# A change to a kernel

A Trainium2 kernel in Tile. Each change is traced through the code before it is run; then its result is given, and at the end why.

## The reference

~~~python
import numpy as np
def setup_inputs():
    m, k, n = 4096, 4096, 4096
    return {
        "a": np.random.randn(m, k).astype(np.float32),
        "b": np.random.randn(k, n).astype(np.float32),
        "bias": np.random.randn(n).astype(np.float32),
    }
def reference(a: np.ndarray, b: np.ndarray, bias: np.ndarray) -> np.ndarray:
    return np.tanh(np.matmul(a, b) + bias)
import numpy as _np_drawn
_drawn = setup_inputs
def setup_inputs():
    _np_drawn.random.seed(43460892)
    return _drawn()
~~~

## The kernel

This version passes the check below.

~~~python
from contextlib import ExitStack
import concourse.bass as bass
import concourse.tile as tile
from concourse import mybir
from concourse._compat import with_exitstack
from concourse.bass import ds
P = 128
QP = 32
NB = 512
NCW = 2 * NB
T = 16
TB = 4
TP = T // 2
G = 2
WARM = 11
fp32 = mybir.dt.float32
fp16 = mybir.dt.float16
ADD = mybir.AluOpType.add
SUB = mybir.AluOpType.subtract
MUL = mybir.AluOpType.mult
TANH = mybir.ActivationFunctionType.Tanh
COPY = mybir.ActivationFunctionType.Copy
PRODUCTS = {
    0: ("m2", "s2", "b11"),
    2: ("m5", "s5", "b22"),
    4: ("m3", "a11", "d3"),
    5: ("m1", "s1", "d1"),
    6: ("m4", "a22", "d4"),
    8: ("m6", "s6", "e6"),
    10: ("m7", "s7", "e7"),
}
SLOTS = 7
QUADS = ("a11", "a12", "a21", "a22")
AQ1 = [f"{i}_{blk}" for blk in (2, 3) for i in ("d3", "d1", "d4", "e6")]
SPILL = (
    [f"e7_{blk}" for blk in range(4)],
    [f"{i}_1" for i in ("d3", "d1", "d4", "e6")],
)
LAND = [f"{i}_0" for i in ("d3", "d1", "d4", "e6")]
@with_exitstack
def kernel_body(
    ctx: ExitStack,
    tc: tile.TileContext,
    a: bass.AP,
    b: bass.AP,
    bias: bass.AP,
    out: bass.AP,
):
    nc = tc.nc
    M, K = a.shape
    K2, N = b.shape
    assert (M, K, K2, N) == (4096, 4096, 4096, 4096)
    NC = N // NCW
    NP = M // (2 * P)
    KQ = K // 4
    singles = ctx.enter_context(tc.tile_pool(name="singles", bufs=1))
    bops = ctx.enter_context(tc.tile_pool(name="bops", bufs=1))
    quads = ctx.enter_context(tc.tile_pool(name="quads", bufs=2))
    sums = ctx.enter_context(tc.tile_pool(name="sums", bufs=3))
    wide = ctx.enter_context(tc.tile_pool(name="wide", bufs=8))
    temps = ctx.enter_context(tc.tile_pool(name="temps", bufs=2))
    outs = ctx.enter_context(tc.tile_pool(name="outs", bufs=3))
    psum = ctx.enter_context(tc.tile_pool(name="psum", bufs=1, space=bass.MemoryType.PSUM))
    dram = ctx.enter_context(tc.tile_pool(name="dram", bufs=1, space=bass.MemoryType.DRAM))
    ctx.enter_context(tc.manual_schedule())
    def tt(out_, in0, in1, op):
        nc.vector.tensor_tensor(out=out_, in0=in0, in1=in1, op=op)
    zeros = singles.tile([P, NB], fp16, name="zeros")
    ident = singles.tile([P, P], fp16, name="ident")
    bias_bc = singles.tile([P, NCW], fp32, name="bias_bc")
    scratch = [dram.tile([P, 4, T, P], fp16, name=f"scratch_{i}") for i in range(NP)]
    def bank(n, s, what):
        two = items[n][2] is not None
        if what == "z":
            return banks[4 + 2 * (n % 2) + (s if two else 0)]
        return banks[(0 if what == "d" else 2) + (s if two else n % 2)]
    items = []
    for c in range(NC):
        order = list(range(NP)) if c % 2 == 0 else list(range(NP - 1, -1, -1))
        duo = tuple(order[:2])
        if c > 0:
            items += [(c, duo, 0, True), (c, duo, 1, True)]
        items += [(c, (i,), None, False) for i in order[2 if c else 2 * G:-2]]
        duo = tuple(reversed(order[-2:]))
        if c < NC - 1:
            items += [(c, duo, 0, False), (c, duo, 1, False)]
        else:
            items += [(c, (i,), None, False) for i in order[-2:]]
    early = {*range(2 * G + 1, NP - 2, 2), NP - 2, NP - 1}
    def again(n):
        return items[n][3]
    def stays(n):
        return n + 2 < len(items) and items[n + 2][3]
    def natural(n):
        c, pairs, part, _ = items[n]
        return not again(n) and (c == 0 or (c == 1 and pairs[0] not in early))
    def kept(n):
        c, pairs, part, _ = items[n]
        return natural(n) and (c == 1 or pairs[0] in early)
    nat, aset = {}, {}
    def load_nat(n, r):
        c, pairs, part, _ = items[n]
        for u in range(2):
            if part is None:
                if n == 0:
                    tl = bops.tile([P, 2, KQ], fp16, name="nat", tag=SPILL[1][2 * r + u])
                else:
                    tl = wide.tile([P, 2, KQ], fp16, name="nat", tag="wide")
                for q in (0, 2, 1, 3):
                    src = a[ds((2 * pairs[0] + r) * P + u * 2 * QP, 2 * QP), ds(q * KQ, KQ)]
                    nc.gpsimd.dma_start(
                        out=tl[ds(q * QP, QP), :, :],
                        in_=src.rearrange("(mb p) k -> p mb k", p=QP),
                    )
            else:
                tl = wide.tile([P, 4, 2, TP * QP], fp16, name="nat", tag="wide")
                for q in (0, 2, 1, 3):
                    for h in range(2):
                        k0 = q * KQ + h * T * QP + part * TP * QP
                        src = a[ds((2 * pairs[u] + r) * P, P), ds(k0, TP * QP)]
                        nc.gpsimd.dma_start(
                            out=tl[ds(q * QP, QP), :, h, :],
                            in_=src.rearrange("(mb p) k -> p mb k", p=QP),
                        )
            nat[n, r, u] = tl
    def quad(n, name):
        if name not in aset[n]:
            aset[n][name] = quads.tile([P, T, P], fp16, name=name, tag=name)
        return aset[n][name]
    def transpose(dst, src, h, t0):
        nt = src.shape[-1] // QP
        split = [(0, nt, "P mb (t x) -> P mb t x")]
        if h == 0 and t0 == 0:
            split = [(0, TB, "P mb (x t) -> P mb t x"), (TB, nt - TB, split[0][2])]
        for t, n, order in split:
            nc.vector.transpose(
                dst[:, ds(t, n), :].rearrange("P t (mb p) -> P mb t p", p=QP),
                src[:, :, ds(t * QP, n * QP)].rearrange(order, x=QP),
            )
    def turn(n, name, u):
        c, pairs, part, _ = items[n]
        r, h = int(name[1]) - 1, int(name[2]) - 1
        t0 = 0
        if part is None:
            src = nat[n, r, u][:, :, ds(h * T * QP, T * QP)]
            dst = quad(n, name)[:, :, ds(u * 2 * QP, 2 * QP)]
        else:
            t0 = part * TP
            src = nat[n, r, u][:, :, h, :]
            dst = quad(n, name)[:, ds(u * TP, TP), :]
        transpose(dst, src, h, t0)
    def stored(n, name):
        c, pairs, part, _ = items[n]
        i = QUADS.index(name)
        if part is None:
            return [(quad(n, name), scratch[pairs[0]][:, i, :, :])]
        return [
            (quad(n, name)[:, ds(s * TP, TP), :], scratch[p][:, i, ds(part * TP, TP), :])
            for s, p in enumerate(pairs)
        ]
    def keep(n, name):
        if kept(n):
            for here, there in stored(n, name):
                nc.sync.dma_start(out=there, in_=here)
    def fetch(n, name):
        for here, there in stored(n, name):
            nc.sync.dma_start(out=here, in_=there)
    def asum(n, name):
        s = aset[n]
        x, y = {
            "s2": ("a21", "a22"), "s5": ("a12", "a11"), "s1": ("a22", "a11"),
            "s6": ("a21", "a11"), "s7": ("a22", "a12"),
        }[name]
        over = {"s6": "a21", "s7": "a12"}.get(name)
        if over is None or stays(n):
            s[name] = sums.tile([P, T, P], fp16, name=name, tag="sum")
        else:
            s[name] = s[over]
        tt(s[name], s[x], s[y], SUB)
    bop, raw = {}, {}
    def new_bop(name, blk):
        bop[name, blk] = bops.tile([P, TB, NB], fp16, name=f"{name}_{blk}", tag=f"{name}_{blk}")
        return bop[name, blk]
    def load_b(dst, c, blk, h, j, t0=0, nt=TB):
        dx, dt = (1, QP) if h or blk else (TB, 1)
        off = b.offset + (h * T * QP + blk * TB * QP + t0 * dt) * N + c * NCW + j * NB
        if nt == 1:
            src = bass.AP(tensor=b.tensor, offset=off, ap=[[KQ * N, 4], [dx * N, QP], [1, NB]])
            nc.gpsimd.dma_start(out=dst[:, t0, :], in_=src)
            return
        for q in (0, 2, 1, 3):
            src = bass.AP(
                tensor=b.tensor, offset=off + q * KQ * N, ap=[[dx * N, QP], [dt * N, nt], [1, NB]]
            )
            nc.gpsimd.dma_start(out=dst[ds(q * QP, QP), ds(t0, nt), :], in_=src)
    def load_raw(name, c, blk):
        raw[name, blk] = wide.tile([P, TB, NB], fp16, name=name, tag="wide")
        load_b(raw[name, blk], c, blk, *((0, 1) if name == "b12" else (1, 0)))
    def load_op(name, c, blk):
        load_b(new_bop(name, blk), c, blk, *((0, 0) if name == "b11" else (1, 1)))
    def bsum(name, blk):
        x, y, op = {
            "d3": ("b12", "b22", ADD), "d1": ("b11", "b22", SUB), "d4": ("b11", "b21", ADD),
            "e6": ("b11", "b12", ADD), "e7": ("b21", "b22", ADD),
        }[name]
        x, y = (bop[i, blk] if (i, blk) in bop else raw[i, blk] for i in (x, y))
        tt(new_bop(name, blk), x, y, op)
    def load_bias(c):
        src = bias[ds(c * NCW, NCW)]
        nc.sync.dma_start(
            out=bias_bc, in_=bass.AP(tensor=src.tensor, offset=src.offset, ap=[[0, P], *src.ap])
        )
    state, asides = {}, {}
    def product(n, what, left, right):
        c, pairs, part, _ = items[n]
        for s, pair in enumerate(pairs):
            st = state.setdefault((n, s), {})
            where = {"m2": "z", "m5": "z", "m1": "z", "m7": "z", "m3": "c", "m4": "d", "m6": "v"}[what]
            st[where] = bank(n, s, where)
            ts_ = range(T) if part is None else range(TP)
            for i, t in enumerate(ts_):
                at = aset[n][left][:, t + s * TP, :]
                tb = t if part is None else part * TP + t
                bt = bop[right, tb // TB][:, tb % TB, :]
                nc.tensor.matmul(
                    st[where], at, bt,
                    start=what == "m2" and i == 0, stop=i == len(ts_) - 1,
                    skip_group_check=True,
                )
            after(n, s, what, st)
    def store(o, pair, r, c, j):
        nc.sync.dma_start(
            out=out[ds((2 * pair + r) * P, P), ds(c * NCW + j * NB, NB)], in_=o
        )
    def new_out():
        return outs.tile([P, NB], fp32, name="o", tag="o")
    def result(src, *where):
        o = new_out()
        nc.scalar.activation(o, src, TANH)
        store(o, *where)
    def after(n, s, what, st):
        c, pairs, part, _ = items[n]
        pair = pairs[s]
        first, last = part in (None, 0), part in (None, 1)
        if what == "m2":
            add21 = bias_bc[:, :NB] if first else asides[pair][0]
            add12 = bias_bc[:, NB:] if first else asides[pair][1]
            st["d"] = bank(n, s, "d")
            tt(st["d"], st["z"], add21, ADD)
            st["s"] = temps.tile([P, NB], fp32, name="s", tag="sc")
            tt(st["s"], st["z"], add12, SUB)
        elif what == "m5":
            st["c"] = bank(n, s, "c")
            tt(st["c"], st["z"], st["s"], SUB)
        elif what == "m3":
            if last:
                st["cs"] = temps.tile([P, NB], fp32, name="cs", tag="sc")
                nc.scalar.copy(st["cs"], st["c"])
                if not first:
                    tt(st["cs"], st["cs"], asides[pair][2], ADD)
                result(st["c"], pair, 0, c, 1)
            else:
                asides[pair] = [
                    tl[:, i]
                    for tl in (wide.tile([P, 2, NB], fp32, name="aside", tag="wide") for _ in range(2))
                    for i in range(2)
                ]
                nc.scalar.copy(asides[pair][1], st["c"])
        elif what == "m1":
            if last:
                st["v"] = bank(n, s, "v")
                tt(st["v"], st["cs"], st["z"], SUB)
            else:
                st["v"] = bank(n, s, "v")
                nc.scalar.activation(st["v"], st["z"], COPY, scale=-1.0)
        elif what == "m4":
            if last:
                st["ds"] = temps.tile([P, NB], fp32, name="ds", tag="ds")
                nc.scalar.copy(st["ds"], st["d"])
                if not first:
                    tt(st["ds"], st["ds"], asides[pair][3], ADD)
                result(st["d"], pair, 1, c, 0)
            else:
                nc.scalar.copy(asides[pair][0], st["d"])
        elif what == "m6":
            if last:
                result(st["v"], pair, 1, c, 1)
            else:
                nc.scalar.copy(asides[pair][2], st["v"])
        else:
            if last:
                o = new_out()
                tt(o, st["ds"], st["z"], SUB)
                nc.scalar.activation(o, o, TANH)
                store(o, pair, 0, c, 0)
            else:
                nc.scalar.activation(asides[pair][3], st["z"], COPY, scale=-1.0)
    work = {}
    def at_slot(slot, f, *args):
        work.setdefault(slot, []).append((f, args))
    def prepare(n):
        s0 = SLOTS * (n - 1)
        if again(n):
            at_slot(s0, lambda: aset[n].update((i, aset[n - 2][i]) for i in QUADS))
        elif natural(n):
            at_slot(s0 - 7, load_nat, n, 1)
            at_slot(s0 - 4, load_nat, n, 0)
            for name, at in (("a22", (0, 0)), ("a21", (2, 2)), ("a11", (3, 4)), ("a12", (5, 5))):
                for u in range(2):
                    at_slot(s0 + at[u], turn, n, name, u)
                at_slot(s0 + at[1], keep, n, name)
        else:
            for name, at in (("a22", 0), ("a21", 1), ("a11", 2), ("a12", 4)):
                at_slot(s0 + at, fetch, n, name)
        late = stays(n)
        at_slot(s0 + 4, asum, n, "s2")
        at_slot(s0 + 6, asum, n, "s5")
        at_slot(s0 + 9, asum, n, "s1")
        at_slot(s0 + (12 if late else 8), asum, n, "s6")
        at_slot(s0 + (15 if late else 13), asum, n, "s7")
    def change(c, part, n):
        s0 = SLOTS * n
        blks = (2 * part, 2 * part + 1)
        for i, blk in enumerate(blks):
            at_slot(s0 + 1, load_op, "b11", c, blk)
            at_slot(s0 + 3, load_op, "b22", c, blk)
            at_slot(s0 + (4 if part else -3), load_raw, "b12", c, blk)
            at_slot(s0 + (8 if part else -2), load_raw, "b21", c, blk)
            at_slot(s0 + 8 + i, bsum, "d3", blk)
            at_slot(s0 + 9 + i, bsum, "e6", blk)
            at_slot(s0 + 11 + i, bsum, "d1", blk)
            at_slot(s0 + 12 + i, bsum, "d4", blk)
            at_slot(s0 + 13 + i, bsum, "e7", blk)
    mb = {}
    def opening_b(names, blk, t0=0, nt=TB):
        for name in names:
            if t0 == 0:
                if name in ("b11", "b22"):
                    new_bop(name, blk)
                else:
                    raw[name, blk] = wide.tile([P, TB, NB], fp16, name=name, tag="wide")
            dst = bop[name, blk] if name in ("b11", "b22") else raw[name, blk]
            load_b(dst, 0, blk, int(name[1]) - 1, int(name[2]) - 1, t0, nt)
    def right(kt, j):
        h, t = divmod(kt, T)
        name = f"b{h + 1}{j + 1}"
        return (bop if h == j else raw)[name, t // TB][:, t % TB, :]
    def mm(m, j, kt, start=False, stop=False):
        h, t = divmod(kt, T)
        nc.tensor.matmul(
            mb[m % 4, j], aq[m, h][:, t, :], right(kt, j),
            start=start, stop=stop, skip_group_check=True,
        )
    def across(ms, k0, k1, fresh=False):
        for kt in range(k0, k1):
            for m in ms:
                for j in range(2):
                    mm(m, j, kt, fresh and kt == k0)
    def down(m, j, k0, k1, fresh=False, stop=False):
        for kt in range(k0, k1):
            mm(m, j, kt, fresh and kt == k0, stop and kt == k1 - 1)
    rows4 = [(m, j) for m in range(4) for j in range(2)]
    g0, g1 = range(4), range(4, 8)
    aq = {}
    for m in g0:
        for h in range(2):
            name = f"a{m % 2 + 1}{h + 1}"
            aq[m, h] = quads.tile([P, T, P], fp16, name=f"o{name}", tag=name)
    for i, (m, h) in enumerate((m, h) for m in g1 for h in range(2)):
        aq[m, h] = bops.tile([P, T, P], fp16, name="ao", tag=AQ1[i])
    spill = {}
    def new_spill(g):
        for i, tag in enumerate(SPILL[g]):
            tl = bops.tile([P, 2, NB], fp32, name="spill", tag=tag)
            for j in range(2):
                spill[4 * g + i, j] = tl[:, j]
    def put_aside(m, j):
        nc.scalar.copy(spill[m, j], mb[m % 4, j])
    def take_up(m, j, with_bias):
        if with_bias:
            tt(mb[m % 4, j], spill[m, j], bias_bc[:, ds(j * NB, NB)], ADD)
        else:
            nc.vector.tensor_copy(mb[m % 4, j], spill[m, j])
    landed = {}
    def land(key, m, k0, nk, tag, nrow=1):
        h, t0 = divmod(k0, T)
        pool = sums if tag == "sum" else bops
        tl = pool.tile([P, 4 * nrow, nk * QP], fp16, name="land", tag=tag)
        for q in (0, 2, 1, 3):
            src = a[ds(m * P, nrow * P), ds(q * KQ + h * T * QP + t0 * QP, nk * QP)]
            nc.gpsimd.dma_start(
                out=tl[ds(q * QP, QP)], in_=src.rearrange("(mb p) k -> p mb k", p=QP)
            )
        landed[key] = (tl, m, k0, nk)
    def turn_in(key, r=0):
        tl, m, k0, nk = landed[key]
        h, t0 = divmod(k0, T)
        transpose(aq[m + r, h][:, ds(t0, nk), :], tl[:, ds(4 * r, 4), :], h, t0)
    nc.vector.memset(zeros, 0.0)
    nc.vector.memset(ident, 1.0)
    def fill(n, w):
        ps = psum.tile([P, NB], fp32, name="warm", tag="ps_0")
        for i in range(n):
            nc.tensor.matmul(
                ps[:, ds(0, w)], zeros[:, :P], zeros[:, :w], start=i == 0, stop=i == n - 1
            )
    fill(WARM, NB)
    first = sums.tile([P, 4, 4, TB * QP], fp16, name="first", tag="sum")
    for m in g0:
        src = a[ds(m * P, P), :].rearrange("p (q k) -> p q k", q=4)[:, :, ds(0, TB * QP)]
        nc.gpsimd.dma_start(out=first[:, m], in_=src)
    nc.gpsimd.affine_select(
        out=ident, in_=ident, compare_op=mybir.AluOpType.is_equal, fill=0.0,
        base=0, pattern=[[-1, P]], channel_multiplier=1,
    )
    for t in range(TB):
        opening_b(("b11", "b12"), 0, t, 1)
    land("g1a0", 4, 0, TP, "sum", 2)
    land("g1a1", 6, 0, TP, "sum", 2)
    opening_b(("b11", "b12"), 1)
    for m in g0:
        land(("g0b", m), m, TB, T - TB, LAND[m])
    opening_b(("b11", "b12"), 2)
    opening_b(("b11", "b12"), 3)
    def turn_first(m, copy):
        tp = psum.tile([P, TB, P], fp16, name="tp", tag=f"ps_{4 + m}")
        for t in range(TB):
            nc.tensor.transpose(tp[:, t, :], first[:, m, :].rearrange("P q (x t) -> P t (q x)", t=TB)[:, t], ident)
        for t in range(0, TB, 2):
            copy(aq[m, 0][:, ds(t, 2), :], tp[:, ds(t, 2), :])
    def row(m):
        for j in range(2):
            i = 2 * m + j
            mb[m, j] = psum.tile([P, NB], fp32, name=f"ps_{i}", tag=f"ps_{i}")
        across((m,), 0, 1, True)
    new_spill(0)
    turn_first(0, nc.vector.tensor_copy)
    turn_first(1, nc.scalar.copy)
    row(0)
    turn_first(2, nc.vector.tensor_copy)
    row(1)
    turn_first(3, nc.scalar.copy)
    row(2)
    row(3)
    banks = [mb[i // 2, i % 2] for i in range(8)]
    for p in range(2):
        for r in range(2):
            turn_in(f"g1a{p}", r)
    across(g0, 1, 2)
    for m, j in rows4:
        down(m, j, 2, TB, stop=True)
        put_aside(m, j)
    land("g1b0", 4, TP, TP, "sum", 2)
    land("g1b1", 6, TP, TP, "sum", 2)
    new_spill(1)
    for m, j in rows4:
        down(4 + m, j, 0, TB, True)
    across(g1, TB, TP - 2)
    for m in g0:
        turn_in(("g0b", m))
    for m, j in rows4:
        down(4 + m, j, TP - 2, TP, stop=True)
        put_aside(4 + m, j)
        take_up(m, j, False)
    land(("g1c", 0), 4, T, T, "sum")
    for i in range(1, 4):
        land(("g1c", i), 4 + i, T, T, LAND[i - 1])
    for blk in range(4):
        opening_b(("b21", "b22"), blk)
    load_bias(0)
    land(("g0c", 0), 0, T, T, LAND[3])
    for m, j in rows4:
        down(m, j, TB, TP)
    across(g0, TP, T - 2)
    for p in range(2):
        for r in range(2):
            turn_in(f"g1b{p}", r)
    for m, j in rows4:
        down(m, j, T - 2, T, stop=True)
        put_aside(m, j)
        take_up(4 + m, j, True)
    rest = [outs, temps, outs, temps, outs, temps, temps]
    tags = ["o", "ds", "o", "ds", "o", "sc", "sc"]
    ended = [0]
    def end(m, j):
        i = ended[0] % len(rest)
        ended[0] += 1
        o = rest[i].tile([P, NB], fp32, name="o", tag=tags[i])
        nc.scalar.activation(o, mb[m % 4, j], TANH)
        store(o, m // 2, m % 2, 0, j)
    def second_visit(slot):
        if slot < -16:
            for m, j in rows4[2 * (slot + 20):][:2]:
                down(4 + m, j, TP, T)
        elif slot < -10:
            k0 = T + 2 * (slot + 16)
            across(g1, k0, k0 + 2)
        elif slot < -8:
            for m, j in rows4[4 * (slot + 10):][:4]:
                down(4 + m, j, 2 * T - TB, 2 * T, stop=True)
                end(4 + m, j)
                take_up(m, j, True)
        elif slot < 0:
            m, j = rows4[slot + 8]
            down(m, j, T, 2 * T, stop=True)
            end(m, j)
    for i in range(4):
        at_slot(-20 + i, turn_in, ("g1c", i))
        at_slot(-15 + i, turn_in, ("g0c", i))
    for i in range(1, 4):
        at_slot(-17, land, ("g0c", i), i, T, T, "sum")
    for slot, name, blk in (
        (-13, "d3", 0), (-12, "d1", 0), (-11, "d4", 0), (-11, "e6", 0), (-8, "e7", 0),
        (-8, "d3", 2), (-7, "d1", 2), (-6, "d4", 2), (-6, "e6", 2), (-5, "e7", 2),
        (-5, "d3", 3), (-4, "d1", 3), (-3, "d4", 3), (-2, "e6", 3), (-1, "e7", 3),
        (0, "d3", 1), (1, "d1", 1), (2, "d4", 1), (3, "e6", 1), (4, "e7", 1),
    ):
        at_slot(slot, bsum, name, blk)
    for n in range(len(items)):
        aset[n] = {}
        prepare(n)
    for c in range(1, NC):
        n = next(n for n in range(len(items)) if items[n][0] == c)
        change(c, 0, n - 2)
        change(c, 1, n - 1)
        at_slot(SLOTS * (n - 1) + 3, load_bias, c)
    for slot in range(-20, SLOTS * len(items) + 4):
        for f, args in work.get(slot, ()):
            f(*args)
        second_visit(slot)
        for pos, p in PRODUCTS.items():
            n, r = divmod(slot - pos, SLOTS)
            if r == 0 and 0 <= n < len(items):
                product(n, *p)
_INS = ['a', 'b', 'bias']
_OUTS = [((4096, 4096), 'float32')]
def kernel(**inputs):
    import numpy as _np
    import concourse.bacc as _bacc
    import concourse.tile as _tile
    from concourse import mybir as _mybir
    from concourse.bass_utils import run_bass_kernel_spmd as _run
    nc = _bacc.Bacc("TRN2", target_bir_lowering=False, num_devices=1)
    arrays, args = {}, []
    for name in _INS:
        a = _np.ascontiguousarray(inputs[name])
        if a.dtype.kind in "iu":
            a = a.astype(_np.int64)
        arrays[f"in_{name}_dram"] = a
        args.append(nc.dram_tensor(f"in_{name}_dram", a.shape, _mybir.dt.from_np(a.dtype), kind="ExternalInput").ap())
    for i, (shape, dtype) in enumerate(_OUTS):
        dt = _mybir.dt.from_np(_np.dtype(dtype))
        args.append(nc.dram_tensor(f"out_{i}_dram", shape, dt, kind="ExternalOutput").ap())
    with _tile.TileContext(nc) as tc:
        kernel_body(tc, *args)
    r = _run(nc, [arrays], core_ids=[0])
    got = tuple(r.results[0][f"out_{i}_dram"] for i in range(len(_OUTS)))
    return got[0]
~~~

## The check

Each version is built for the chip and then run in the instruction-level simulator with its race detector on. The run must end, and the outputs must be finite and agree with the reference within bounds. A version can fail by a data race, a semaphore race, a deadlock, NaN or inf, wrong values, a read of memory that it has not written, or a refusal by the build. The simulator fills memory that was never written with NaN and refuses most reads of bytes that still belong to an earlier tile. Tile gives a tile its slot at its first write; tiles of one tag take their slots in the order in which the code first writes them, while other ready work may be reordered; a deadlock over slots is found when the kernel is built. The race detector takes semaphore waits and drains, with what follows from them, as order. Queue order serves between TensorE's matmuls and transposes, except in the row-tile case below; on another engine it does not order a compute instruction's write after an earlier compute instruction's read, whatever the distance. It also counts as data races, when nothing orders them, two engines on one PSUM bank and 32-partition quadrant, reads included; two matmuls from different row tiles of one tiling mode into one bank and quadrant; and two Pool instructions in which different Q7 cores both read or both write the same 16 partitions, the cores being counted from each operand's start partition. A wait on an engine's compute instruction covers its earlier compute instructions. Most reads of SBUF or PSUM bytes last written under another tensor's name are refused, padding included.

## Change 1, to the kernel above

~~~diff
--- before.py
+++ after.py
@@ -31,7 +31,7 @@
 }
 SLOTS = 7
 QUADS = ("a11", "a12", "a21", "a22")
-AQ1 = [f"{i}_{blk}" for blk in (2, 3) for i in ("d3", "d1", "d4", "e6")]
+AQ1 = [[f"{i}_{blk}" for i in ("d3", "d1", "d4", "e6")] for blk in (2, 3)]
 SPILL = (
     [f"e7_{blk}" for blk in range(4)],
     [f"{i}_1" for i in ("d3", "d1", "d4", "e6")],
@@ -181,12 +181,12 @@
     def new_bop(name, blk):
         bop[name, blk] = bops.tile([P, TB, NB], fp16, name=f"{name}_{blk}", tag=f"{name}_{blk}")
         return bop[name, blk]
-    def load_b(dst, c, blk, h, j, t0=0, nt=TB):
+    def load_b(dst, c, blk, h, j, t0=0, nt=TB, one=None):
         dx, dt = (1, QP) if h or blk else (TB, 1)
         off = b.offset + (h * T * QP + blk * TB * QP + t0 * dt) * N + c * NCW + j * NB
         if nt == 1:
             src = bass.AP(tensor=b.tensor, offset=off, ap=[[KQ * N, 4], [dx * N, QP], [1, NB]])
-            nc.gpsimd.dma_start(out=dst[:, t0, :], in_=src)
+            (one or nc.gpsimd).dma_start(out=dst if one else dst[:, t0, :], in_=src)
             return
         for q in (0, 2, 1, 3):
             src = bass.AP(
@@ -305,7 +305,10 @@
         elif natural(n):
             at_slot(s0 - 7, load_nat, n, 1)
             at_slot(s0 - 4, load_nat, n, 0)
-            for name, at in (("a22", (0, 0)), ("a21", (2, 2)), ("a11", (3, 4)), ("a12", (5, 5))):
+            turns = (("a22", (0, 0)), ("a21", (2, 2)), ("a11", (3, 4)), ("a12", (5, 5)))
+            if n == 0:
+                turns = (("a21", (1, 1)), ("a22", (2, 2)), ("a11", (4, 4)), ("a12", (5, 5)))
+            for name, at in turns:
                 for u in range(2):
                     at_slot(s0 + at[u], turn, n, name, u)
                 at_slot(s0 + at[1], keep, n, name)
@@ -313,7 +316,7 @@
             for name, at in (("a22", 0), ("a21", 1), ("a11", 2), ("a12", 4)):
                 at_slot(s0 + at, fetch, n, name)
         late = stays(n)
-        at_slot(s0 + 4, asum, n, "s2")
+        at_slot(s0 + (4 if n else 3), asum, n, "s2")
         at_slot(s0 + 6, asum, n, "s5")
         at_slot(s0 + 9, asum, n, "s1")
         at_slot(s0 + (12 if late else 8), asum, n, "s6")
@@ -326,11 +329,12 @@
             at_slot(s0 + 3, load_op, "b22", c, blk)
             at_slot(s0 + (4 if part else -3), load_raw, "b12", c, blk)
             at_slot(s0 + (8 if part else -2), load_raw, "b21", c, blk)
-            at_slot(s0 + 8 + i, bsum, "d3", blk)
-            at_slot(s0 + 9 + i, bsum, "e6", blk)
-            at_slot(s0 + 11 + i, bsum, "d1", blk)
-            at_slot(s0 + 12 + i, bsum, "d4", blk)
-            at_slot(s0 + 13 + i, bsum, "e7", blk)
+            s1 = s0 + 2 * part + i
+            at_slot(s1 + 8, bsum, "d3", blk)
+            at_slot(s1 + 9, bsum, "e6", blk)
+            at_slot(s1 + 11, bsum, "d1", blk)
+            at_slot(s1 + 12, bsum, "d4", blk)
+            at_slot(s1 + 13, bsum, "e7", blk)
     mb = {}
     def opening_b(names, blk, t0=0, nt=TB):
         for name in names:
@@ -360,14 +364,17 @@
         for kt in range(k0, k1):
             mm(m, j, kt, fresh and kt == k0, stop and kt == k1 - 1)
     rows4 = [(m, j) for m in range(4) for j in range(2)]
+    swapped = [(m, j) for m in (1, 0, 3, 2) for j in range(2)]
+    H1 = (2, 0, 1, 3)
     g0, g1 = range(4), range(4, 8)
     aq = {}
     for m in g0:
         for h in range(2):
             name = f"a{m % 2 + 1}{h + 1}"
             aq[m, h] = quads.tile([P, T, P], fp16, name=f"o{name}", tag=name)
-    for i, (m, h) in enumerate((m, h) for m in g1 for h in range(2)):
-        aq[m, h] = bops.tile([P, T, P], fp16, name="ao", tag=AQ1[i])
+    for m in g1:
+        for h in range(2):
+            aq[m, h] = bops.tile([P, T, P], fp16, name="ao", tag=AQ1[h][m - 4])
     spill = {}
     def new_spill(g):
         for i, tag in enumerate(SPILL[g]):
@@ -376,11 +383,8 @@
                 spill[4 * g + i, j] = tl[:, j]
     def put_aside(m, j):
         nc.scalar.copy(spill[m, j], mb[m % 4, j])
-    def take_up(m, j, with_bias):
-        if with_bias:
-            tt(mb[m % 4, j], spill[m, j], bias_bc[:, ds(j * NB, NB)], ADD)
-        else:
-            nc.vector.tensor_copy(mb[m % 4, j], spill[m, j])
+    def add_bias(m, j, to):
+        tt(to, spill[m, j], bias_bc[:, ds(j * NB, NB)], ADD)
     landed = {}
     def land(key, m, k0, nk, tag, nrow=1):
         h, t0 = divmod(k0, T)
@@ -413,15 +417,26 @@
         out=ident, in_=ident, compare_op=mybir.AluOpType.is_equal, fill=0.0,
         base=0, pattern=[[-1, P]], channel_multiplier=1,
     )
-    for t in range(TB):
+    early_b = [bops.tile([P, 2, NB], fp32, name="early_b", tag=SPILL[1][t]) for t in range(2)]
+    new_bop("b11", 0)
+    raw["b12", 0] = wide.tile([P, TB, NB], fp16, name="b12", tag="wide")
+    for t in range(2):
+        for j in range(2):
+            load_b(early_b[t][:, j], 0, 0, 0, j, t, 1, nc.sync)
+    for t in range(2):
+        nc.vector.tensor_copy(bop["b11", 0][:, t], early_b[t][:, 0])
+        nc.scalar.copy(raw["b12", 0][:, t], early_b[t][:, 1])
+    for t in range(2, TB):
         opening_b(("b11", "b12"), 0, t, 1)
     land("g1a0", 4, 0, TP, "sum", 2)
     land("g1a1", 6, 0, TP, "sum", 2)
     opening_b(("b11", "b12"), 1)
-    for m in g0:
-        land(("g0b", m), m, TB, T - TB, LAND[m])
+    land("g0b", 0, TB, TB, LAND[0], 4)
     opening_b(("b11", "b12"), 2)
+    land("g0x0", 0, TP, TP, LAND[1], 2)
+    land("g0x1", 2, TP, TP, LAND[2], 2)
     opening_b(("b11", "b12"), 3)
+    land("g1x0", 4, TP, TP, LAND[3], 2)
     def turn_first(m, copy):
         tp = psum.tile([P, TB, P], fp16, name="tp", tag=f"ps_{4 + m}")
         for t in range(TB):
@@ -433,6 +448,10 @@
             i = 2 * m + j
             mb[m, j] = psum.tile([P, NB], fp32, name=f"ps_{i}", tag=f"ps_{i}")
         across((m,), 0, 1, True)
+    def turn_pairs(key):
+        for p in range(2):
+            for r in range(2):
+                turn_in(f"{key}{p}", r)
     new_spill(0)
     turn_first(0, nc.vector.tensor_copy)
     turn_first(1, nc.scalar.copy)
@@ -443,42 +462,38 @@
     row(2)
     row(3)
     banks = [mb[i // 2, i % 2] for i in range(8)]
-    for p in range(2):
-        for r in range(2):
-            turn_in(f"g1a{p}", r)
+    turn_pairs("g1a")
     across(g0, 1, 2)
     for m, j in rows4:
         down(m, j, 2, TB, stop=True)
         put_aside(m, j)
-    land("g1b0", 4, TP, TP, "sum", 2)
-    land("g1b1", 6, TP, TP, "sum", 2)
+    land("g1x1", 6, TP, TP, "sum", 2)
+    land(("g1c", 0), 4, T, T, "sum")
+    land(("g1c", 1), 5, T, T, "sum")
     new_spill(1)
     for m, j in rows4:
         down(4 + m, j, 0, TB, True)
     across(g1, TB, TP - 2)
     for m in g0:
-        turn_in(("g0b", m))
+        turn_in("g0b", m)
     for m, j in rows4:
         down(4 + m, j, TP - 2, TP, stop=True)
         put_aside(4 + m, j)
-        take_up(m, j, False)
-    land(("g1c", 0), 4, T, T, "sum")
-    for i in range(1, 4):
-        land(("g1c", i), 4 + i, T, T, LAND[i - 1])
-    for blk in range(4):
+        nc.vector.tensor_copy(mb[m, j], spill[m, j])
+    land(("g1c", 2), 6, T, T, LAND[0])
+    for m, j in rows4:
+        down(m, j, TB, TP)
+    turn_pairs("g0x")
+    land(("g1c", 3), 7, T, T, LAND[1])
+    for blk in H1:
         opening_b(("b21", "b22"), blk)
     load_bias(0)
-    land(("g0c", 0), 0, T, T, LAND[3])
-    for m, j in rows4:
-        down(m, j, TB, TP)
     across(g0, TP, T - 2)
-    for p in range(2):
-        for r in range(2):
-            turn_in(f"g1b{p}", r)
+    turn_pairs("g1x")
     for m, j in rows4:
         down(m, j, T - 2, T, stop=True)
         put_aside(m, j)
-        take_up(4 + m, j, True)
+        add_bias(4 + m, j, mb[m, j])
     rest = [outs, temps, outs, temps, outs, temps, temps]
     tags = ["o", "ds", "o", "ds", "o", "sc", "sc"]
     ended = [0]
@@ -493,27 +508,29 @@
             for m, j in rows4[2 * (slot + 20):][:2]:
                 down(4 + m, j, TP, T)
         elif slot < -10:
-            k0 = T + 2 * (slot + 16)
+            i = slot + 16
+            k0 = T + H1[i // 2] * TB + i % 2 * 2
             across(g1, k0, k0 + 2)
         elif slot < -8:
-            for m, j in rows4[4 * (slot + 10):][:4]:
+            for m, j in swapped[4 * (slot + 10):][:4]:
                 down(4 + m, j, 2 * T - TB, 2 * T, stop=True)
                 end(4 + m, j)
-                take_up(m, j, True)
+                nc.scalar.copy(mb[m, j], spill[m, j])
         elif slot < 0:
-            m, j = rows4[slot + 8]
+            m, j = swapped[slot + 8]
             down(m, j, T, 2 * T, stop=True)
             end(m, j)
-    for i in range(4):
+    for i, m in enumerate((1, 0, 3, 2)):
         at_slot(-20 + i, turn_in, ("g1c", i))
-        at_slot(-15 + i, turn_in, ("g0c", i))
-    for i in range(1, 4):
-        at_slot(-17, land, ("g0c", i), i, T, T, "sum")
+        at_slot(-17, land, ("g0c", m), m, T, T, "sum" if i else LAND[3])
+        at_slot((-10, -8, -7, -4)[i], turn_in, ("g0c", m))
+    for i, (m, j) in enumerate(rows4):
+        at_slot(-16 + i // 3, add_bias, m, j, spill[m, j])
     for slot, name, blk in (
-        (-13, "d3", 0), (-12, "d1", 0), (-11, "d4", 0), (-11, "e6", 0), (-8, "e7", 0),
-        (-8, "d3", 2), (-7, "d1", 2), (-6, "d4", 2), (-6, "e6", 2), (-5, "e7", 2),
-        (-5, "d3", 3), (-4, "d1", 3), (-3, "d4", 3), (-2, "e6", 3), (-1, "e7", 3),
-        (0, "d3", 1), (1, "d1", 1), (2, "d4", 1), (3, "e6", 1), (4, "e7", 1),
+        (-13, "d3", 2), (-13, "d1", 2), (-12, "d4", 2), (-12, "e6", 2),
+        (-11, "d3", 0), (-11, "d1", 0), (-11, "d4", 0), (-8, "d3", 3), (-7, "e7", 0),
+        (-6, "e6", 0), (-5, "e7", 2), (-3, "d1", 3), (-2, "d4", 3), (-1, "e6", 3),
+        (0, "d3", 1), (0, "e7", 3), (2, "d1", 1), (3, "d4", 1), (5, "e6", 1), (7, "e7", 1),
     ):
         at_slot(slot, bsum, name, blk)
     for n in range(len(items)):
~~~

### Trace

1. The diff in its order.
- `AQ1` becomes two lists: h=0 in blk 2 tags, h=1 in blk 3 tags.
- `load_b` gets `one`, an issuing engine for nt=1.
- `prepare(0)` turns a21 first, and s2 moves to s0+3.
- `change` delays part 1 sums by two slots.
- `swapped` and `H1` are new orders; `take_up` becomes `add_bias`.
- `early_b` (fp32, tags d3_1, d1_1) is loaded by sync and cast by DVE and ACT.
- Landings are recut: g0b, g0x0/1, g1x0/1, g1c, g0c over the LAND and sum tags.
- The second visit uses H1 and swapped, with `nc.scalar.copy` into `mb`; the bsum table is reordered.

2. `early_b`: does each byte get a writer? `load_b(early_b[t][:, j], 0, 0, 0, j, t, 1, nc.sync)` writes [128, 512] fp32 from fp32 `b`. There is no cast, which the Trainium skill's DMA page would limit to GpSimd. With blk 0, dx=4 and dt=1, so the row offset is t, as in the fp16 path. The copies fill t=0,1 of b11_0 and b12_0. `for t in range(2, TB)` fills t=2,3, and since t0 is not 0 no new tile is made. `new_spill(1)` takes d3_1 and d1_1 only at its later put_aside, after the casts. Closed.

3. Landing coverage of `aq`. For g0: `first` gives t 0..3. g0b (k0=4, nk=4, nrow=4) is [P,16,128], 4096 bytes, and `turn_in("g0b", m)` takes rows 4m..4m+3 into t 4..7. g0x0 and g0x1 (k0=8, nk=8) give t 8..15 for m 0,1 and 2,3. For g1: g1a gives 0..7 and g1x gives 8..15; g1c gives h=1. g0c gives h=1 for g0. Only t0=0 with h=0 uses the interleaved order, so the H order matches `b`. Readers: `down(m,j,TB,TP)` follows the g0b turns, `across(g0,TP,..)` follows g0x, and slot -20 follows g1x. Complete.

4. LAND tags, bufs=1. d3_0: g0b, then g1c2 (after the g0b turns), turned at -18, then d3 blk 0 at -11. d1_0: g0x0, g1c3 after `turn_pairs("g0x")`, turned at -17, d1 at -11. d4_0: g0x1, then d4 at -11. e6_0: g1x0, then g0c m=1 landed at -17, turned at -10, then e6 at -6. Every old tile's last read precedes the next first write.

5. Sum tag, bufs=3: first, g1a0, g1a1, g1x1, g1c0, g1c1, g0c0, g0c3, g0c2, s2, s5, s1. The turns of g1x1 (before the visit), g1c0 (-20) and g1c1 (-19) precede the loads at -17. g0c turns at -8, -7, -4 precede s2 (-4), s5 (-1), s1 (2). For s2 only one freed slot is needed, and m=0's is free at -8. No cycle.

6. Quads tags, bufs=2, with n=0's a21 turned earlier. Visits: m=1 at -8,-7; m=0 at -6,-5; m=3 at -4,-3; m=2 at -2,-1. a22: aq[1,1] written -10, aq[3,1] at -7, item 0 at -5, after aq[1,1]'s last read at -7. a12: aq[0,1] at -8, aq[2,1] at -4, item 0 at -2, after -5. a21 at -6 and a11 at -3 reuse h=0 tiles last read before the visit. s2 at -4 reads a21 (-6) and a22 (-5); s5 at -1 reads a11 (-3) and a12 (-2). Turns of g0c at -10, -8, -7, -4 precede the matmuls at -8, -6, -4, -2. Product m2 at slot 0 finds s2.

7. Do blk 2 and blk 3 tags free in time? h=0 of g1 is last read at -17; d3/d1 blk 2 come at -13, d4/e6 at -12. h=1 is last read at -10 (m 5, 4) and -9 (7, 6); d3_3 comes at -8, d1_3 at -3. This holds.

8. H1 sums over k: i=0..5 give k0 = 24, 26, 16, 18, 20, 22, and `down` adds 28..31. Each h=1 step occurs once per g1 row. `swapped` holds each of the eight pairs once. All 20 bsums occur: five names over four blocks.

9. Spill 0 (e7 tags). `add_bias(m, j, spill[m, j])` runs in place at -16..-14, three, three and two; the copies into `mb` are at -10 and -9, once per pair. g1 receives its bias through `add_bias(4 + m, j, mb[m, j])`, once each. e7_0 at -7, e7_2 at -5, e7_3 at 0 and e7_1 at 7 come later. Spill 1 tags: nat of item 0 at -14 and -11 after the last add_bias; turned by -5 and -2; then d3_1 at 0, d1_1 2, d4_1 3, e6_1 5. Users: m3 at 4, m1 at 5, m4 at 6, m6 at 8, m7 at 10. All met.

10. `nc.scalar.copy(mb[m, j], spill[m, j])` follows `end(4+m, j)`, an ACT read of that bank. Can the write race with that read on the same engine? Tile tracks read-then-write on a tile and emits the wait. The copy is fp32 into PSUM, legal for ScalarE. The Trainium skill's PSUM page says engine writes leave the has_written bits alone; the bits are set by the earlier matmuls, so the matmuls without start add to the seed. Bank use by PE waits on the copy by the same tracking.

11. Wide, bufs=8: four b12 and four b21 fill it. load_nat(1,1) at -7 needs two. b12_2 is free after -12, b12_0 only after e6_0 at -6, one slot later in the text. Does that lock? The waiting DMA sits on the Pool queue, and e6_0 needs b11_0, b12_0 and the e6_0 tag, none of which needs that DMA. The first DVE reader is item 1's turn at slot 0. The earlier order had the same shape, with b12_2 freed at -6. load_nat(1,0) at -4 takes slots freed by PE at -2 (b21_2, b21_0); load_nat(2,1) takes b12_3 and b21_3 by slot 0; load_nat(2,0) at 3 takes item 1's r=1 tiles, freed at 2. No later DVE work is awaited by its own reader.

12. `change` part 1, with S the first slot of the new column's item: b12 raws live from S-3 to e6 at S+4 and S+5, b21 raws from S+1 to e7 at S+8 and S+9. The asides at S+4 need four, and the previous ones ended by S-1. The part 0 raws ended at S. Four plus four is exactly eight. load_nat for pair 12 at S+7 finds two free b12 slots; at S+10 two aside tiles and the b21 slots are free. Pair 13 is fetched. Readers: m3 of part 1 at S+11, d3 at S+3 and S+4; m7 at S+17, e7 at S+8 and S+9. Old e6 is last read at S+1 and e7 at S+3. Closed.

13. Forecast: no fault was met. Tightest is the full wide pool at -7 and S+4, which closes because the releasing bsums depend on none of the waiting loads. The riskiest new access is the ACT copy into `mb` after `end`, closed by Tile's tracking of the shared tile. Residual doubt lies in slot order at build time. The version should pass.

Verdict before the run: it passes the check (chance of passing: 85 in 100).

### Result

The version passed the check. It also gave the right result on a Trainium2 chip.

## Why change 1 passed

A near version deadlocked:

~~~text
DeadlockException: Deadlock detected!
Tile e6_0_921 (needed by I-922, InstTensorTensor from kernel.py::67) is waiting for a slot of tag 'e6_0' (without tag= or offset=, a tile's tag is its name) of pool 'bops' (bufs=1); all of that tag's slots are held by land_643.
Tile nat_897 (needed by I-898, InstDMACopy from kernel.py::111) is waiting for a slot of tag 'wide' of pool 'wide' (bufs=8); all of that tag's slots are held by b12_141, b12_169, b12_204, b21_451, b21_461, b21_471, b21_481, nat_892.
If the tiles on a line above must be live at the same time, raise bufs= for their tag or give some of them another tag.
  line 571, in kernel: with _tile.TileContext(nc) as tc:
~~~

From that version to this one:

~~~diff
--- before.py
+++ after.py
@@ -523,5 +523,5 @@
     for i, m in enumerate((1, 0, 3, 2)):
         at_slot(-20 + i, turn_in, ("g1c", i))
-        at_slot(-17, land, ("g0c", m), m, T, T, LAND[3] if i == 3 else "sum")
+        at_slot(-17, land, ("g0c", m), m, T, T, "sum" if i else LAND[3])
         at_slot((-10, -8, -7, -4)[i], turn_in, ("g0c", m))
     for i, (m, j) in enumerate(rows4):
~~~

`bops` has one buffer per tag, and `LAND[3]` is tag `e6_0`. The code makes `(-6, "e6", 0)` write a new tile of that tag, so the landing in it must be turned before slot -6. `"sum" if i else LAND[3]` gives the tag to i = 0, row block 1, which `(-10, -8, -7, -4)[i]` turns at -10. The other three rotate through "sum".

The near version gave it to i = 3, row block 2, turned only at -4. Both the e6_0 add and that turn are vector instructions written in that order, which `tc.manual_schedule()` keeps in this kernel, so the add waits for a slot that only a later vector instruction releases. The message says so: `e6_0_921` waits and `land_643` holds the slot, likely the landing of row block 2.

The second line follows from it. The eight holders are three b12, four b21 and `nat_892`. b12_2 has gone after its e6 at -12. b12_0 is released by the same blocked add, so `nat_897`, likely the second tile of `load_nat(1, 1)` at -7, cannot start. With the tag free from -10 the add runs, b12_0 leaves and the load proceeds, although it is written one slot before the add. The rule, one live tile per slot, comes from the code's `bufs=1` and the message.

The trace in hindsight. Step 4 decided it: "g0c m=1 landed at -17, turned at -10, then e6 at -6". Step 11 added the link to the pool "wide": the waiting load needs b12_0 from that add, and the add needs nothing from the load. One step is false, without harm to the forecast. Step 12 says that the asides at S+4 need four wide slots and so make exactly eight, but a tile takes its slot at its first write. The m3 copy at S+4 writes only `asides[pair][1]`, which is one tile per pair, and the tile of `asides[pair][2]` and `[3]` is first written after m6 at S+8. At S+4 the asides therefore hold two slots beside the four raws, and the pool is not full there as steps 12 and 13 say. The recount confirms turns at -10, -8, -7, -4, visits from -8 to -1, and twenty sums.

Step 13 ranked the ACT copy as riskiest and named only the wide pool as tight; the near run shows that the single `e6_0` slot was the closer edge. Its doubt about slot order is settled by the build, and the chip result was right too. No step rested on left-out lines.

To carry over. When landings are dealt out over tags with one buffer, check for each tag that the landing's last reader is written before the next tile of that tag, above all when both are on one engine. Then check which full pool waits on that writer.
